# A change to a kernel

A Trainium2 kernel in raw Bass. Each change is traced through the code before it is run; then its result is given, and at the end why.

## The inputs

From the reference program:

~~~python
D_MODEL = 1024
BATCH = 1
SEQ = 256
DEPTH = 1
HEAD_DIM = 64
N_Q_HEADS = 8
N_KV_HEADS = 2
Q_GROUP = N_Q_HEADS // N_KV_HEADS
Q_WIDTH = N_Q_HEADS * HEAD_DIM
KV_WIDTH = N_KV_HEADS * HEAD_DIM
AXIS_DIM = HEAD_DIM // 2
ROPE_THETA = 10000.0
Q_BLOCK = 128
GRID_W = 64
LRU_WIDTH = D_MODEL
LRU_BLOCKS = 16
LRU_BLOCK_W = LRU_WIDTH // LRU_BLOCKS
CONV_WIDTH = 4
CONV_PAD = (1, 2)
RG_C = 8.0
N_BRANCHES = 2
IN_WIDTH = Q_WIDTH + 2 * KV_WIDTH + 2 * LRU_WIDTH + N_BRANCHES * D_MODEL
SPLITS = (Q_WIDTH, Q_WIDTH + KV_WIDTH, Q_WIDTH + 2 * KV_WIDTH,
          Q_WIDTH + 2 * KV_WIDTH + LRU_WIDTH, Q_WIDTH + 2 * KV_WIDTH + 2 * LRU_WIDTH)
N_EXPERTS = 32
TOP_K = 4
D_FF = D_MODEL
SWIGLU_LIMIT = 7.0
SWIGLU_ALPHA = 1.702
DISPATCH_BLOCK = 256
NORM_EPS = 1e-6
kernel_name = 'hybrid_gqa_rglru_moe_encoder'
_drawn_inputs = setup_inputs
def setup_inputs(seed: int = 0) -> dict:
    key = jax.random.key(seed)
    ks = jax.random.split(key, 24)
    f32 = jnp.float32
    nrm = lambda k, shape, fan_in: jax.random.normal(k, shape, f32) * (fan_in ** -0.5)
    small = lambda k, shape: 0.01 * jax.random.normal(k, shape, f32)
    gain = lambda k, shape: 1.0 + 0.05 * jax.random.normal(k, shape, f32)
    u = jax.random.uniform(ks[13], (DEPTH, 2, LRU_WIDTH), f32, 0.9, 0.999)
    s = u ** (1.0 / RG_C)
    lru_lambda = jnp.log(s) - jnp.log1p(-s)
    return {
        'x': jax.random.normal(ks[0], (BATCH, SEQ, D_MODEL), f32),
        'norm1_g': gain(ks[1], (DEPTH, D_MODEL)),
        'w_in': nrm(ks[2], (DEPTH, D_MODEL, IN_WIDTH), D_MODEL),
        'b_in': small(ks[3], (DEPTH, IN_WIDTH)),
        'q_norm_g': gain(ks[4], (DEPTH, HEAD_DIM)),
        'k_norm_g': gain(ks[5], (DEPTH, HEAD_DIM)),
        'conv_w': nrm(ks[6], (DEPTH, CONV_WIDTH, LRU_WIDTH), CONV_WIDTH),
        'conv_b': small(ks[7], (DEPTH, LRU_WIDTH)),
        'lru_wa': nrm(ks[8], (DEPTH, 2, LRU_BLOCKS, LRU_BLOCK_W, LRU_BLOCK_W), LRU_BLOCK_W),
        'lru_ba': small(ks[9], (DEPTH, 2, LRU_BLOCKS, LRU_BLOCK_W)),
        'lru_wi': nrm(ks[10], (DEPTH, 2, LRU_BLOCKS, LRU_BLOCK_W, LRU_BLOCK_W), LRU_BLOCK_W),
        'lru_bi': small(ks[11], (DEPTH, 2, LRU_BLOCKS, LRU_BLOCK_W)),
        'lru_lambda': lru_lambda,
        'w_attn_o': nrm(ks[14], (DEPTH, Q_WIDTH, D_MODEL), Q_WIDTH),
        'w_lru_o': nrm(ks[15], (DEPTH, LRU_WIDTH, D_MODEL), LRU_WIDTH),
        'w_out': nrm(ks[16], (DEPTH, D_MODEL, D_MODEL), D_MODEL),
        'norm2_g': gain(ks[17], (DEPTH, D_MODEL)),
        'w_router': nrm(ks[18], (DEPTH, D_MODEL, N_EXPERTS), D_MODEL),
        'b_router': small(ks[19], (DEPTH, N_EXPERTS)),
        'w_gu': nrm(ks[20], (DEPTH, N_EXPERTS, D_MODEL, 2 * D_FF), D_MODEL),
        'b_gu': small(ks[21], (DEPTH, N_EXPERTS, 2 * D_FF)),
        'w_down': nrm(ks[22], (DEPTH, N_EXPERTS, D_FF, D_MODEL), D_FF),
        'b_down': small(ks[23], (DEPTH, N_EXPERTS, D_MODEL)),
        'final_g': gain(ks[12], (D_MODEL,)),
    }
def setup_inputs(seed=0):
    import zlib
    import numpy as np
    out = dict(_drawn_inputs(seed))
    spreads = {}
    factors = {'q_norm_g': 3.595,
     'k_norm_g': 3.316,
     'lru_ba': 22.193,
     'lru_bi': 13.862,
     'b_gu': 8.0,
     'b_down': 8.0}
    for name, (base, spread) in spreads.items():
        noise = np.random.default_rng([zlib.crc32(name.encode()), seed]).standard_normal(out[name].shape)
        drawn = base * np.exp(spread * noise) if base else spread * noise
        out[name] = __import__('jax').numpy.asarray(drawn.astype(out[name].dtype))
    for name, factor in factors.items():
        out[name] = (out[name] * factor).astype(out[name].dtype)
    return out
~~~

## The kernel

This version passes the check below. Parts that the changes do not touch are left out, as marked.

~~~python
import numpy as np
import concourse.bass as bass
from concourse import mybir
from contextlib import ExitStack
P = 128
D = 1024
TOK = 256
T = TOK // P
KD = D // P
HD = 64
NQ, NKV = 8, 2
NH = NQ + NKV
QW, KVW = NQ * HD, NKV * HD
QKV = QW + 2 * KVW
GRID_W = 64
# ... lines 16 to 19 left out
NE, TOPK = 32, 4
FF = 1024
LIMIT, ALPHA = 7.0, 1.702
BANK = 512
# ... lines 24 to 27 left out
UNROLL = 4
AHEAD = 2
CAP = 64
ROUNDS = TOK // CAP
# ... lines 32 to 36 left out
def encoder_layer(nc, x, consts, squares, rows, pre, w_lru, w_gu, w_down, b_down, out):
# ... lines 38 to 41 left out
    with ctx:
        def sb(name, shape, dt=f32):
            return ctx.enter_context(nc.sbuf_tensor(name, shape, dt))
        def sem(name):
            return ctx.enter_context(nc.semaphore(name))
# ... lines 47 to 112 left out
        pair_out = [lru[:, 5120:6144], lru[:, 6144:7168]]
        sel_next, sel_gate = by_t(lru[:, 7168:7296]), by_t(lru[:, 7296:7552])
        sgT = [by_t(lru[:, 7552:7808]), by_t(lru[:, 7808:8064])]
# ... lines 116 to 137 left out
        x2_cols = lambda t, h: x2[:, t, h * BANK:(h + 1) * BANK].rearrange("p (r q) -> p q r", r=4)
        bdn, gateT = pair_out[1][0:NE, :], sgT[1][0:NE, :, :]
        gv = gub.rearrange("p (j h n) -> p j h n", j=KD, h=2)
        as3 = lambda b: b.rearrange("p (j n) -> p j n", j=KD)
        ps = ctx.enter_context(nc.psum_tensor("ps", [P, 8, BANK], f32))
        def half(bank, h):
            return ps[:, bank, h * TOK:(h + 1) * TOK]
        cst_in, tables_in, sq_in, bias_in, late_in, out_done_dma = (
            sem(n) for n in ("cst_in", "tables_in", "sq_in", "bias_in", "late_in", "out_stored"))
        x_in = [sem(f"x_in{t}") for t in range(T)]
        ident_in, first_half = sem("ident_in"), sem("first_half_in")
        slot_full = [sem(f"slot_full{i}") for i in range(SLOTS)]
        extra_full = [sem(f"extra_full{i}") for i in range(2)]
        half_full = {k: sem(f"half_full{k}") for k in (41, 43, 40)}
        fin_in = sem("fin_g_in")
        router_in = sem("router_weights_in")
        lruw_in = sem("lru_weights_in")
        split_hi, split_lo = sem("chunk_high"), sem("chunk_low")
        h_hi, h_lo = sem("h_high"), sem("h_low")
        lru_free, rec_ok, rec_high, rec_low, attn_high, attn_low = (
            sem(n) for n in ("lru_scaled", "recurrent_ok", "recurrent_high", "recurrent_low", "attn_high", "attn_low"))
        chunk_used = [sem(f"chunk_used{j}") for j in range(PER)]
        gu_done, dn_done = chunk_used[3], chunk_used[5]
        v_step, a_step = sem("v_step"), sem("a_step")
        sq_sum, var_inv, rstd_ok, normed = sem("sq_sum"), sem("var_inv"), sem("rstd_ok"), sem("normed")
        tposed, hT_v = sem("tposed"), sem("hT_v")
        ones_ok, rstd_row, first_high = sem("ones_ok"), sem("rstd_row"), sem("first_h_high")
        group_done, group_read = sem("group_done"), sem("group_read")
        qkv_done, qkv_ok = sem("qkv_done"), sem("qkv_ok")
        conv_ok, conv_half = sem("conv_ok"), sem("conv_half")
        margins = sem("margins")
        gate_ps, gate_read, lru_x, lru_t, lru_w, lru_s, lru_unit = (
            sem(n) for n in ("lru_gate_ps", "lru_gate_read", "lru_exp", "lru_t", "lru_w", "lru_s", "lru_unit"))
        gelu_ok, xT_v, xT_a, wrg_ok, warm_ok = (
            sem(n) for n in ("gelu_ok", "x2T_v", "x2T_a", "router_weights_ok", "warm_ok"))
        tables_ok, scale_ok = sem("rope_tables_ok"), sem("q_scale_ok")
        lam_e, lam_ok, hb_ok = sem("lam_exp"), sem("lam_ok"), sem("half_bias_ok")
        qk_inv, qk_rs, rot_ok, qk_tp, qk_cp = sem("qk_inv"), sem("qk_rs"), sem("rot_ok"), sem("qk_tposed"), sem("qk_copied")
        score_ps, max_ok, exp_ok, prob_ok, pT_ps, pT_ok, pv_ps, attn_ok = (
            sem(n) for n in ("score_ps", "max_ok", "exp_ok", "prob_ok", "probT_ps", "probT_ok", "pv_ps", "attn_ok"))
        branch_ps, merged_ok, mixed_ps, x2_ok = sem("branch_ps"), sem("merged_ok"), sem("mixed"), sem("x2_ok")
        logit_ps, top_ok, ex_ok, mask_ok, rank_ps, gateT_ps, cols_ok, passes_ok, tri_ok = (
            sem(n) for n in ("logit_ps", "top_ok", "top_exp_ok", "mask_ok", "rank_ps", "gateT_ps",
                             "cols_ok", "passes_ok", "tri_ok"))
        sel_ok, xg_ps, xg_cp, xT_ps, xg_ok, gu_v, gu_a, tp_ps, tp_read, sgate_ok, sg_ps, sg_ok = (
            sem(n) for n in ("sel_ok", "xg_ps", "xg_copied", "xgT_ps", "xg_ok", "gu_copied_v", "gu_copied_a", "tp_ps",
                             "tp_read", "sel_gate_ok", "sgT_ps", "sgT_ok"))
        g_ok, sig_ok, u_ok, a1_ok, act_ok, out_ok, y_ok = (
            sem(n) for n in ("g_clamped", "sigmoid_ok", "u_clamped", "gated_ok", "act_ok", "out_ok", "y_ok"))
# ... lines 187 to 193 stand in the diff
        CHUNKS, UNIT = 8, CH // 2
        PLACE = [2 * (c % PAIRS) for c in range(CHUNKS)]
        UNITS = [(8, 0), (8, 1), (9, 0), (9, 1), (10, 0), (10, 1), (11, 0), (11, 1), (13, 0), (13, 1),
                 (12, 0), (12, 1), (14, 0), (14, 1)]
        UNIT_SLOT = [4, 5, 0, 1, 4, 5, 0, 1, LOWS, 4, 5, 0, 1, LOWS]
        UNIT_FREED = [(group_done, 16), (group_done, 16), (group_done, 20), (group_done, 20), (group_done, 26),
                      (group_done, 28), (group_done, 30), (group_done, 32), (gate_ps, 32), (branch_ps, 2),
                      (branch_ps, 3), (branch_ps, 4), (branch_ps, 6), (branch_ps, 7)]
        BR_UNIT, MIX_UNIT = 4, 10
        SLOT_ORDER = [2, 3, 4, 5, 0, 1, LOWS, SLOTS - 1]
        EARLIER = [PLACE.count(s) + UNIT_SLOT.count(s) for s in range(SLOTS - 1)] + [1]
        FREED = {2: (group_done, 24), 4: (branch_ps, KD), 5: (mixed_ps, 1), 0: (mixed_ps, 2), 1: (mixed_ps, 3),
                 LOWS: (mixed_ps, 4)}
        EXTRA = (3, 42)
        HALVES = {41: x_flat, 43: pbuf[:, 0:2048], 40: xr_flat[:, 0:2048]}
        GU_FIRST = [lru[:, 0:1024], lru[:, 5120:6144], lru[:, 2048:3072], lru[:, 3072:4096]]
        SP_UNROLL = 2 * UNROLL
        RING_CHUNKS = [k for k in range(PER * SP_UNROLL) if k not in EXTRA]
        SINGLES = len(RING_CHUNKS) - 2
        def chunk_no(n, j):
            return j if isinstance(n, int) and n == 0 else PER * n - 2 + j
        def step_of(k):
            return (0, k) if k < 4 else divmod(k + 2, PER)
        def slot(s):
            return ring[s]
        CONSUMED = ([(group_done, 4), (group_done, 8), (qkv_done, T), (qkv_done, 2 * T)]
                    + [(group_done, 12)])
        IN_CHUNK, Q_CHUNK = [0, 1, 4, 5, 6, 7], 2
        CAST_V, UNIT_CAST_V = (5,), (2, 3)
        SCORES_AT, VALUES_FROM, VALUES_AT = (16, 19, 22, 25), (19, 22, 25, 28), (21, 23, 26, 29)
        def casts_before(c):
            return 2 * sum(b not in CAST_V for b in range(c))
        WIDTH = [KD * 2 * KVW if c == Q_CHUNK + 1 else CH for c in range(CHUNKS)]
        def low(c):
            return ring_r[PLACE[c]][:, 0:WIDTH[c]]
        def high(c):
# ... lines 230 to 253 left out
        LAST_AFTER = [(nj[0] + (1 if nj[1] < 4 else AHEAD), nj[1]) for nj in (divmod(j - SLOTS, PER) for j in range(2))]
# ... lines 255 to 260 left out
        def _(sp):
# ... lines 262 to 265 left out
            def expert_load(k):
# ... lines 267 to 269 left out
                if i >= SLOTS:
                    n0, j0 = step_of(RING_CHUNKS[i - SLOTS])
                    sp.wait_ge(chunk_used[j0], n0 + 1 if j0 < 4 else n0 + AHEAD)
                elif s in FREED:
# ... lines 274 to 285 left out
            for c in range(1, CHUNKS):
# ... lines 287 to 289 left out
                if c == 1:
                    sp.dma_start(pbuf[:, 0:QKV + HD], rows[0:1, 0:QKV + HD].to_broadcast([P, QKV + HD])
                                 ).then_inc(bias_in, 16)
                    sp.dma_start(gain_k, rows[0:1, QKV + QW:QKV + QW + HD].to_broadcast([P, HD])).then_inc(bias_in, 16)
                    o = QKV + NH * HD
                    sp.dma_start(brt[:, :], rows[0:1, o:o + NE].to_broadcast([P, NE])).then_inc(bias_in, 16)
                if c == 2:
                    sp.dma_start(cst[:, C_COS:C_WR], consts[:, C_COS:C_WR]).then_inc(tables_in, 16)
                    for h in range(2):
                        for b in range(2):
                            of, to = slice(64 * h, 64 * h + 64), slice(b, P, 2)
# ... lines 301 to 343 left out
            n_pass = sp.value_load(passes[0:1, 0:1], min_val=NE, max_val=NE * ROUNDS)
            n_last = sp.value_load(passes[0:1, 1:2], min_val=NE - UNROLL, max_val=NE * ROUNDS - UNROLL)
            def loop_load(n, i, g, e):
                s = SLOT_ORDER[(PER * i - 2 + 2 * g - len(EXTRA)) % SLOTS]
                n0, j0 = divmod(2 * g + 1 - SLOTS, PER)
                sp.wait_ge(chunk_used[j0], sp.snap(n + (i + n0 + (1 if j0 < 4 else AHEAD))))
                sp.dma_start(pair[s // 2][:, :], pair_src(bass.ds(e, 1), g)).then_inc(slot_full[s], 16)
            def last_load(i, j):
                s = SLOT_ORDER[(PER * i - 2 + j - len(EXTRA)) % SLOTS]
                n0, j0 = divmod(j - SLOTS, PER)
                sp.wait_ge(chunk_used[j0], sp.snap(n_last + (i + n0 + (1 if j0 < 4 else AHEAD))))
                e = NE - UNROLL + i
                sp.dma_start(slot(s), expert_src(e if j < 4 else e - 1, j)).then_inc(slot_full[s], 16)
            with sp.Fori(SP_UNROLL, n_last, UNROLL) as n:
                for i in range(UNROLL):
                    e = sp.snap(sp.to_reg((n + i) & (NE - 1)), min_val=0, max_val=NE - 1)
                    e_before = sp.snap(sp.to_reg((n + i - 1) & (NE - 1)), min_val=0, max_val=NE - 1)
                    for g in range(PER // 2):
                        loop_load(n, i, g, e if g < 2 else e_before)
            for i in range(UNROLL):
                for j in range(PER):
                    last_load(i, j)
            for j, (after, used) in enumerate(LAST_AFTER):
                sp.wait_ge(chunk_used[used], sp.snap(n_pass + after))
# ... lines 368 to 370 left out
            for n in range(2 * T):
                t, cols = n // 2, slice((n % 2) * BANK, (n % 2 + 1) * BANK)
# ... lines 373 to 376 left out
        def _(act):
# ... lines 378 to 388 left out
            def split_high(c, parts=range(2)):
# ... lines 390 to 392 left out
                for i in parts:
                    if c == 0:
                        act.wait_ge(*((first_half, 16), landed(0))[i])
                    nc.scalar.activation(high(c)[:, i * w:(i + 1) * w], whole(c)[:, i * w:(i + 1) * w],
                                         ACT.Copy).then_inc(split_hi, 1)
            def unit_split_high(u):
                act.wait_ge(*unit_landed(u))
                nc.scalar.activation(unit_high(u), unit_whole(u), ACT.Copy).then_inc(split_hi, 1)
            def group(i):
# ... lines 402 to 409 left out
                elif i < 16:
# ... lines 411 to 429 left out
            def lru_decay(u, part):
# ... lines 431 to 438 left out
                elif part == 1:
# ... lines 440 to 449 left out
            def copy_qk():
                for j in range(2):
                    act.wait_ge(qk_tp, j + 1)
                    nc.scalar.activation(qT[:, 2 * j:2 * j + 2, :].rearrange("p a n -> p (a n)"), ps[:, j, :],
                                         ACT.Copy).then_inc(qk_cp, 1)
                act.wait_ge(qk_tp, 3)
                nc.scalar.activation(kT[:, :, :].rearrange("p a n -> p (a n)"), ps[:, 2, :], ACT.Copy).then_inc(qk_cp, 1)
# ... lines 457 to 460 left out
            root(1, slice(0, T))
# ... lines 462 to 464 left out
            nc.scalar.activation(hT_hi[:, 0:4], hT[:, 0:4], ACT.Copy).then_inc(first_high, 1)
# ... lines 466 to 506 left out
            def pair_probs(j):
# ... lines 508 to 510 left out
                nc.scalar.activation(pbuf[:, 2 * T * TOK:], ps[:, 2:4, :].rearrange("p b n -> p (b n)"),
                                     ACT.Copy).then_inc(pT_ok, 1)
# ... lines 513 to 515 left out
            def recurrent_high(u):
# ... lines 517 to 519 left out
                nc.scalar.activation(rec_hi[u], xc[:, 4 * u:4 * u + 4, :], ACT.Copy).then_inc(rec_high, 1)
            def attention_high():
                act.wait_ge(attn_ok, NQ // 2)
                nc.scalar.activation(attn_hi, attnT[:, :, :], ACT.Copy).then_inc(attn_high, 1)
# ... lines 524 to 537 left out
            pair_probs(1)
            lru_decay(1, 2)
            pair_exps(2)
            group_pair(22)
            lru_root(1)
            pair_probs(2)
            pair_exps(3)
            group_pair(24)
            recurrent_high(0)
            unit_split_high(4)
            group_pair(26)
            pair_probs(3)
            unit_split_high(5)
            group_pair(28)
            recurrent_high(1)
            attention_high()
            unit_split_high(6)
            group_pair(30)
            load_sqrt_table(2)
            for u in range(7, len(UNITS)):
                unit_split_high(u)
            act.wait_ge(out_ok, 1 + AHEAD)
            act.dma_start(bdn, b_down).then_inc(late_in, 16)
            for t in range(T):
                act.wait_ge(x2_ok, 2 * t + 2)
                nc.scalar.activation(qT_flat, x2[:, t, :], ACT.Square, accum_out=ssum[:, t:t + 1]).then_inc(sq_sum, 1)
                act.wait_ge(tposed, KD + 2 * t + 2)
                nc.scalar.activation(x2T[:, t, 4:8, :].rearrange("p k n -> p (k n)"), ps[:, 5, :],
                                     ACT.Copy).then_inc(xT_a, 1)
                root(2 + t, slice(t, t + 1))
            for t in range(T):
                act.wait_ge(top_ok, t + 1)
                nc.scalar.activation(ex4[:, t, :], top8[:, t, 0:TOPK], ACT.Exp, bias=nmax[:, t:t + 1],
                                     accum_out=esum[:, t:t + 1]).then_inc(ex_ok, 1)
            def at_least(sem_, value):
                act.wait_ge(sem_, value if isinstance(value, int) else act.snap(value))
# ... lines 574 to 585 stand in the diff
                at_least(gu_done, n + 1)
                nc.scalar.activation(gu_sb[:, BANK:2 * BANK], ps[:, 5, :], ACT.Copy).then_inc(gu_a, 1)
                if first:
                    o = QKV + NH * HD + NE
# ... lines 590 to 596 stand in the diff
                step(n, n % UNROLL, n == 0)
            act.wait_ge(passes_ok, 2)
            n_pass = act.value_load(passes[0:1, 0:1], min_val=NE, max_val=NE * ROUNDS)
            n_last = act.value_load(passes[0:1, 1:2], min_val=NE - UNROLL, max_val=NE * ROUNDS - UNROLL)
            with act.Fori(SP_UNROLL, n_last, UNROLL) as n:
                for i in range(UNROLL):
                    step(n + i, i)
# ... lines 604 to 610 stand in the diff
                                     ps[:, 2 * t:2 * t + 2, :], ACT.Square,
                                     accum_out=ssum[:, t:t + 1]).then_inc(sq_sum, 1)
                root(4 + t, slice(t, t + 1))
        @block.vector
        def _(dve):
            steps = [0]
            def link(ins):
                steps[0] += 1
                ins.then_inc(v_step, 1)
                dve.wait_ge(v_step, steps[0])
            def inverse_variance(sums, value):
                dve.wait_ge(sq_sum, value)
                link(nc.vector.tensor_scalar(sums, sums, 1.0 / D, EPS, ALU.mult, ALU.add))
                nc.vector.reciprocal(sums, sums).then_inc(var_inv, 1)
            def rstd_diagonal():
                dve.wait_ge(ident_in, 16)
                dve.wait_ge(rstd_ok, 1)
                for t in range(T):
                    nc.vector.tensor_scalar(diag[:, t * P:(t + 1) * P], ident, rstd[:, t:t + 1], None,
                                            ALU.mult).then_inc(normed, 1)
            def normalized():
                dve.wait_ge(rstd_row, 1)
                link(nc.vector.tensor_copy(rstd_sb, half(*rstd_ps)))
                for k in range(KD):
                    nc.vector.scalar_tensor_tensor(out=hT[:, k, :], in0=half(k // 2, k % 2),
                                                   scalar=cst[:, C_G1 + k:C_G1 + k + 1], in1=rstd_sb,
                                                   op0=ALU.mult, op1=ALU.mult).then_inc(hT_v, 1)
            nc.vector.memset(warm, 1.0).then_inc(warm_ok, 1)
            nc.vector.memset(all_ones, 1.0).then_inc(ones_ok, 1)
            nc.vector.memset(xr[:, :, 0:PAD_L], 0.0)
            nc.vector.memset(xr[:, :, PAD_L + TOK:], 0.0).then_inc(margins, 1)
            dve.wait_ge(cst_in, 16)
            nc.vector.tensor_scalar(hb, hb, 0.5, None, ALU.mult).then_inc(hb_ok, 1)
            nc.vector.tensor_scalar(cst[:, C_LB:C_LB + 32], cst[:, C_LB:C_LB + 32], 0.5, None,
                                    ALU.mult).then_inc(hb_ok, 1)
            inverse_variance(ssum, T)
# ... lines 647 to 735 left out
            sides = ((slice(0, NQ), NQ, cos_q, sin_q), (slice(NQ, NH), NKV, cos_k, sin_k))
            for t in range(T):
                s5 = qk4[:, t].rearrange("p h (a b i) -> p h a b i", a=2, b=2)
                d5 = v3.rearrange("p h (a b i) -> p h a b i", a=2, b=2)
                for hs, n, cos, sin in sides:
# ... lines 741 to 757 left out
            rows = lambda b: b.rearrange("p (d c n) -> p d c n", d=2, c=4)
            def lru_input(u):
                dve.wait_ge(gate_read, 16 * (u + 1))
                for d in range(2):
                    link(nc.vector.scalar_tensor_tensor(out=rows(lruI)[:, d], in0=rows(lruI)[:, d], scalar=1.0,
# ... lines 763 to 770 left out
            def lru_scan(u):
                dve.wait_ge(lru_free, u + 1)
                for c in range(4):
                    for d in range(2):
                        a, b, h = rows(lruA)[:, d, c, :], rows(lruI)[:, d, c, :], rows(lruR)[:, d, c, :]
# ... lines 776 to 780 left out
            def lru_sum(u):
                nc.vector.tensor_tensor(xc[:, 4 * u:4 * u + 4, :], rows(lruR)[:, 0], rows(lruR)[:, 1],
                                        ALU.add).then_inc(lru_unit, 1)
            def recurrent_branch(u):
# ... lines 785 to 787 left out
                cs = slice(4 * u, 4 * u + 4)
                nc.vector.tensor_tensor(xc[:, cs, :], xc[:, cs, :], gelu[:, cs, :], ALU.mult).then_inc(rec_ok, 1)
            def recurrent_low(u):
                dve.wait_ge(rec_high, u + 1)
                cs = slice(4 * u, 4 * u + 4)
# ... lines 793 to 870 left out
            nc.vector.memset(pair_out[1], 0.0).then_inc(out_ok, 1 + AHEAD)
            nc.vector.memset(sgT[1], 0.0).then_inc(zeros, 1)
            nc.vector.memset(sgT[0], 0.0).then_inc(zeros, 1)
# ... lines 874 to 876 left out
            def second_residual(n):
# ... lines 878 to 882 left out
                nc.vector.scalar_tensor_tensor(out=x2_cols(t, h), in0=as_cols(ps[:, n, :]), scalar=0.5,
                                               in1=as_cols(x_sb[:, t, h * BANK:(h + 1) * BANK]), op0=ALU.mult,
# ... lines 885 to 936 left out
            def value(v):
                return v if isinstance(v, int) else dve.snap(v)
# ... lines 939 to 945 left out
            nc.vector.tensor_scalar(passes[:, 1:2], rnd, float(NE), -float(UNROLL), ALU.mult, ALU.add).then_inc(passes_ok, 1)
# ... lines 947 to 951 left out
            nc.vector.tensor_copy(gateT, ps[0:NE, 6, 0:TOK].rearrange("p (t n) -> p t n", t=T)).then_inc(sg_ok, 2)
            dve.wait_ge(cols_ok, ROUNDS - 1)
            dve.wait_ge(mask_ok, T + 1)
            def column(n):
                return slice(n, n + 1) if isinstance(n, int) else bass.ds(dve.snap(n), 1)
# ... lines 957 to 961 left out
            def step(n, i, last=False):
                n1 = value(n + 1)
                if not last:
# ... lines 965 to 968 left out
                    nc.vector.tensor_scalar(sel_gate[:, t, o:o + CAP], slotno[:, 0:CAP], rank_col[:, t, column(n)],
                                            gate[:, t, e], ALU.is_equal, ALU.mult).then_inc(sgate_ok, 1)
                if i % 2 == 1:
                    dve.wait_ge(sg_ps, n1)
                    nc.vector.tensor_copy(sgT[i // 2], ps[:, 6, 0:T * P].rearrange("p (t n) -> p t n", t=T)
                                          ).then_inc(sg_ok, 2)
                dve.wait_ge(gu_done, n1)
                nc.vector.tensor_copy(gu_sb[:, 0:BANK], ps[:, 4, :]).then_inc(gu_v, 1)
                if not last:
                    scale_gathered(n + 1, i + 1)
                dve.wait_ge(tp_ps, n1)
                if isinstance(n, int):
                    bias = cst[:, C_BGU + 16 * n:C_BGU + 16 * (n + 1)]
                else:
                    bias = cst[:, bass.ds(dve.snap((n & (NE - 1)) * 16) + C_BGU, 16)]
                tp0 = 6 if isinstance(n, int) and n == 0 else 4
                nc.vector.tensor_tensor(gub.rearrange("p (j n) -> p j n", j=16),
                                        ps[:, tp0:tp0 + 2, :].rearrange("p b (j n) -> p (b j) n", n=CAP),
                                        bias.unsqueeze(2).to_broadcast([P, 16, CAP]), ALU.add).then_inc(tp_read, 1)
                dve.wait_ge(tp_read, n1)
                nc.vector.tensor_scalar(gv[:, :, 0, :], gv[:, :, 0, :], LIMIT, None, ALU.min).then_inc(g_ok, 1)
                nc.vector.tensor_scalar(gv[:, :, 1, :], gv[:, :, 1, :], LIMIT, -LIMIT, ALU.min, ALU.max).then_inc(u_ok, 1)
                dve.wait_ge(g_ok, n1)
                dve.wait_ge(u_ok, n1)
                nc.vector.scalar_tensor_tensor(out=gv[:, :, 1, :], in0=gv[:, :, 1, :], scalar=1.0, in1=gv[:, :, 0, :],
                                               op0=ALU.add, op1=ALU.mult).then_inc(a1_ok, 1)
                dve.wait_ge(a1_ok, n1)
                dve.wait_ge(sig_ok, n1)
                nc.vector.tensor_tensor(actT[i % 2], gv[:, :, 1, :], as3(sig), ALU.mult).then_inc(act_ok, 1)
            select(1)
            for n in range(SP_UNROLL):
                step(n, n % UNROLL)
            n_pass = dve.value_load(passes[0:1, 0:1], min_val=NE, max_val=NE * ROUNDS)
            n_last = dve.value_load(passes[0:1, 1:2], min_val=NE - UNROLL, max_val=NE * ROUNDS - UNROLL)
            with dve.Fori(SP_UNROLL, n_last, UNROLL) as n:
                for i in range(UNROLL):
# ... lines 1005 to 1012 stand in the diff
                dve.wait_ge(rstd_ok, 4 + t)
                for h in range(2):
                    cols = slice(h * BANK, (h + 1) * BANK)
                    nc.vector.scalar_tensor_tensor(out=x_sb[:, t, cols], in0=ps[:, 2 * t + h, :], scalar=rstd[:, t:t + 1],
                                                   in1=fin_g[:, cols], op0=ALU.mult, op1=ALU.mult).then_inc(fin_ok, 1)
        @block.gpsimd
        def _(pool):
            pool.wait_ge(bias_in, 48)
            pool.wait_ge(tables_in, 16)
            halves = lambda b: b.rearrange("p t (a b i) -> p t a b i", a=2, b=2)
            cos_in, sin_in = (cst[:, o:o + T * HD].rearrange("p (t d) -> p t d", t=T) for o in (C_COS, C_SIN))
            for gain, cos, sin in ((gain_q, cos_q, sin_q), (gain_k, cos_k, sin_k)):
                nc.gpsimd.tensor_tensor(cos, cos_in, gain.unsqueeze(1).to_broadcast([P, T, HD]),
                                        ALU.mult).then_inc(tables_ok, 1)
                other = gain.rearrange("p (a b i) -> p a b i", a=2, b=2)
                for b in range(2):
                    nc.gpsimd.tensor_tensor(halves(sin)[:, :, :, b], halves(sin_in)[:, :, :, b],
                                            other[:, :, 1 - b].unsqueeze(1).to_broadcast([P, T, 2, HD // 4]),
                                            ALU.mult).then_inc(tables_ok, 1)
        @block.tensor
        def _(pe):
            def chunk_in(c):
                pe.wait_ge(split_lo, c + 1)
            def product(dst, sides, start=True, stop=True, ahead=()):
                for q, (a, b) in enumerate(((0, 0), (1, 0), (0, 1))):
                    for signal, value in (ahead[q] if ahead else ()):
                        pe.wait_ge(signal, value)
                    for k, (st, mv) in enumerate(sides):
                        ins = nc.tensor.matmul(dst, st[a], mv[b], start=start and q == 0 and k == 0,
                                               stop=stop and q == 2 and k == len(sides) - 1)
                return ins
            def chunk(c, k):
                return [b.rearrange("p (k n) -> p k n", k=k) for b in (high(c), low(c))]
            def unit(u, k):
                return [b.rearrange("p (k n) -> p k n", k=k) for b in (unit_high(u), unit_low(u))]
            def transposes(rows):
                for t in range(T):
                    pe.wait_ge(x_in[t], 16)
                    for k in range(KD):
                        o = (k % 2) * TOK + t * P
                        ins = nc.tensor.transpose(ps[:, k // 2, o:o + P], rows[:, t, k::KD], ident)
                        if t == T - 1:
                            ins.then_inc(tposed, 1)
            def rstd_rows():
                pe.wait_ge(ones_ok, 1)
                for t in range(T):
                    pe.wait_ge(normed, t + 1)
                    cols = slice(t * P, (t + 1) * P)
                    ins = nc.tensor.matmul(half(*rstd_ps)[:, cols], all_ones, diag[:, cols], start=True, stop=True)
                ins.then_inc(rstd_row, 1)
            def group(i):
# ... lines 1064 to 1074 left out
                cols = slice((i % per) * P, (i % per + 1) * P)
# ... lines 1076 to 1113 left out
            for part in range(2):
# ... lines 1115 to 1117 left out
                for t in range(T):
                    toks = slice(t * P, (t + 1) * P)
# ... lines 1120 to 1140 left out
            def scores(j):
                if j >= 1:
                    pe.wait_ge(exp_ok, 2 * T * j)
                for t in range(T):
                    for a in range(2):
                        rs = slice(64 * a, 64 * a + 64)
                        ins = nc.tensor.matmul(ps[:, a, t * TOK:(t + 1) * TOK], qT[rs, j, t * P:(t + 1) * P],
                                               kT[rs, 2 * j // (NQ // NKV), :], start=True, stop=True)
# ... lines 1149 to 1186 left out
            def branches(g):
                first = 12 * g
                if g >= 2:
                    pe.wait_ge(merged_ok, g - 1)
                w = [[b[:, q % BLOCKS, :] for b in w_br[q // BLOCKS]] for q in range(first, first + 12)]
                recurrent = [(w[k], (rec_hi[k // 4][:, k % 4, :], rec_lo[:, k, :])) for k in range(KD)]
                attention = [(w[KD + k], (attn_hi[:, k, :], attn_lo[:, k, :])) for k in range(4)]
                u = BR_UNIT + (first + KD - 1) // BLOCKS
# ... lines 1195 to 1204 left out
                u = BR_UNIT + (first + 11) // BLOCKS
# ... lines 1206 to 1208 left out
            def mix_bank(n, c):
                w = unit(MIX_UNIT + c // 2, 2)
                toks, o = slice(n // 2 * P, (n // 2 + 1) * P), (n % 2) * BANK
                return product(ps[:, n, :], [((merged_hi[:, c, toks], merged_lo[:, c, toks]),
                                              [b[:, c % 2, o:o + BANK] for b in w])],
# ... lines 1214 to 1236 left out
            def second_transposes(t):
# ... lines 1238 to 1240 left out
                for k in range(KD):
                    o = (k % 4) * P
                    bank = 4 + 2 * t if k < 4 else 5
                    ins = nc.tensor.transpose(ps[:, bank, o:o + P], x2[:, t, k * P:(k + 1) * P], ident)
# ... lines 1245 to 1285 left out
            def at_least(sem_, value):
                pe.wait_ge(sem_, value if isinstance(value, int) else pe.snap(value))
            def gather_tile(t):
                for h in range(2):
                    ins = nc.tensor.matmul(ps[64 * h:64 * h + 64, 7, :], sel_next[:, t, :],
                                           x2[:, t, h * BANK:(h + 1) * BANK], start=(t == 0), stop=(t == T - 1))
                return ins
            def gather(n):
                at_least(sel_ok, n * T + T)
# ... lines 1295 to 1297 left out
            def gathered_transposes(n):
                at_least(xg_cp, n + 1)
# ... lines 1300 to 1302 left out
            def scatter(pair, n, opens=False, last=False):
                return nc.tensor.matmul(ps[:, n, :], sgT[pair][:, n // 2, :],
                                        pair_out[pair][:, (n % 2) * BANK:(n % 2 + 1) * BANK], start=opens, stop=last)
            def ring_ready(c, n, i, single):
# ... lines 1307 to 1311 left out
                if isinstance(n, int) or c % 2 == 0:
                    at_least(slot_full[s], before + 16 * (EARLIER[s] + c // SLOTS + 1))
                elif single:
# ... lines 1315 to 1318 left out
            def gate_up(n, i, j, single=False):
                c = chunk_no(n, j) if isinstance(n, int) else j - 2
                if isinstance(n, int) and c == EXTRA[0]:
                    pe.wait_ge(extra_full[0], 16 * len(GU_FIRST))
                elif isinstance(n, int) and c == EXTRA[1]:
                    pe.wait_ge(extra_full[1], 16)
                    rows = [late[:, r * 2048:(r + 1) * 2048] for r in range(2)]
                else:
                    s = ring_ready(c, n, i, single)
                    rows = [slot(s)[:, r * 2048:(r + 1) * 2048] for r in range(2)]
                    if isinstance(n, int) and c in HALVES:
                        pe.wait_ge(half_full[c], 16)
                        rows[1] = HALVES[c]
                for r in range(2):
                    k = 2 * j + r
                    for b in range(2):
                        for side in range(2):
                            o = side * FF + b * BANK
                            if isinstance(n, int) and c == EXTRA[0]:
                                w = GU_FIRST[2 * r + side][:, b * BANK:(b + 1) * BANK]
                            else:
                                w = rows[r][:, o:o + BANK]
                            ins = nc.tensor.matmul(ps[64 * side:64 * side + 64, 4 + b, :], xgT[i % 2][:, k, :], w,
                                                   start=(k == 0), stop=(k == KD - 1))
                ins.then_inc(chunk_used[j], 1)
            def down_rows(i, s, j, r, bank=6):
                w = slot(s).rearrange("p (r n) -> p r n", r=4)
                k = 4 * j + r
                for side in range(2):
                    ins = nc.tensor.matmul(ps[64 * side:64 * side + 64, bank, :], actT[(i - 1) % 2][:, k, :],
                                           w[:, r, side * BANK:(side + 1) * BANK], start=(k == 0), stop=(k == KD - 1))
                return ins
            def down_chunk(n, i, j, single):
                return ring_ready(PER * n - 2 + 4 + j if isinstance(n, int) else 2 + j, n, i, single)
            def down(n, i, s, j, rows=range(4)):
                for r in rows:
                    ins = down_rows(i, s, j, r)
                ins.then_inc(chunk_used[4 + j], 1 + AHEAD if isinstance(n, int) and n == 1 else 1)
            def step(n, i, first=False, last=False, single=False):
                at_least(xg_ok, n + 1)
                second = isinstance(n, int) and n == 1
                if not first and not second:
                    at_least(tp_read, n)
                gate_up(n, i, 0, single)
                if second:
# ... lines 1364 to 1370 stand in the diff
                    for t in range(T):
                        ins = nc.tensor.transpose(ps[:, 6, t * P:(t + 1) * P], sel_gate[:, t, :], ident)
                    ins.then_inc(sg_ps, 2)
# ... lines 1374 to 1383 stand in the diff
                if isinstance(n, int) and n >= UNROLL:
                    residual_in_bank(n - UNROLL)
                if not first:
                    at_least(act_ok, n)
                    if i % 2 == 1:
                        at_least(sg_ok, n + 3)
                    at_least(out_ok, n * 2 + 1)
                    s = down_chunk(n, i, 0, single)
                    down_rows(i, s, 0, 0)
                at_least(gu_v, n + 1)
                at_least(gu_a, n + 1)
                if first:
                    pe.wait_ge(sg_ok, 2)
                for j in range(KD):
                    if first and j == 4:
                        pe.wait_ge(xg_ok, 2)
                    bank = (6 if first else 4) + j // 4
                    ins = nc.tensor.transpose(ps[:, bank, j % 4 * P:(j % 4 + 1) * P], gu_sb[:, j::KD], ident)
                ins.then_inc(tp_ps, 1)
                if not first:
                    down(n, i, s, 0, range(1, 4))
                    down(n, i, down_chunk(n, i, 1, single), 1)
            pe.wait_ge(sel_ok, 1)
            gather_tile(0)
            keep_warm(7)
            ranks(1)
            keep_warm(6)
            pe.wait_ge(sel_ok, T)
            gather_tile(1).then_inc(xg_ps, 1)
            keep_warm(6)
            gathered_transposes(0)
            pe.wait_ge(mask_ok, T + 1)
            for t in range(T):
                ins = nc.tensor.transpose(ps[0:NE, 6, t * P:(t + 1) * P], gate[:, t, :], ident)
            ins.then_inc(gateT_ps, 1)
            keep_warm(3)
            step(0, 0, True)
            pe.wait_ge(late_in, 16)
            for n in range(1, SP_UNROLL):
                step(n, n % UNROLL)
            n_pass = pe.value_load(passes[0:1, 0:1], min_val=NE, max_val=NE * ROUNDS)
            n_last = pe.value_load(passes[0:1, 1:2], min_val=NE - UNROLL, max_val=NE * ROUNDS - UNROLL)
            with pe.Fori(SP_UNROLL, n_last, UNROLL) as n:
                for i in range(UNROLL):
                    step(n + i, i)
# ... lines 1429 to 1443 stand in the diff
    parts = [w_in[:, :, o:o + 512], w_in[:, :, o + 512:o + 1024], w_in[:, :, 0:QW]]
    gates = np.zeros((2, P, 4, 4, P), np.float32)
    for m, w in enumerate((a["lru_wa"][0, 0], a["lru_wi"][0, 0], a["lru_wa"][0, 1], a["lru_wi"][0, 1])):
        for r in range(2):
            rs = slice(64 * r, 64 * r + 64)
            gates[:, rs, m, :, rs] = w[r::2].reshape(2, 4, 64, 64).transpose(0, 2, 1, 3)
    kv = w_in[:, :, QW:QKV].reshape(P, -1)
    kv = np.concatenate([kv, np.zeros((P, CH - kv.shape[1]), np.float32)], axis=1)
    rest = [w_in[:, :, o + 1024 + 512 * i:o + 1536 + 512 * i] for i in range(6)]
    mix = [w.transpose(1, 0, 2) for w in a["w_out"][0].reshape(2, 4, P, D)]
    both = np.concatenate([a["w_lru_o"][0], a["w_attn_o"][0]]).reshape(12, P, KD, P).transpose(1, 2, 0, 3)
    both = both.reshape(P, 3, CH).transpose(1, 0, 2)
    chunks = parts + [kv] + rest + [both[0], both[1], mix[0], both[2], mix[1]]
    pre = np.stack([np.ascontiguousarray(c).reshape(P, CH) for c in chunks])
    chan = lambda v: v.reshape(-1, P).T
    rows = TOK // GRID_W
    f32 = np.float32
    inv = THETA ** (-np.arange(0, HD // 2, 2, dtype=f32) / (HD // 2))
    row = np.repeat(np.arange(rows), GRID_W).astype(f32)
    colm = np.tile(np.arange(GRID_W), rows).astype(f32)
    ang_r, ang_c = row[:, None] * inv[None], colm[:, None] * inv[None]
    cos = np.concatenate([np.cos(ang_r)] * 2 + [np.cos(ang_c)] * 2, axis=1).astype(f32)
    sin = np.concatenate([-np.sin(ang_r), np.sin(ang_r), -np.sin(ang_c), np.sin(ang_c)], axis=1).astype(f32)
    tiles = lambda t: t.reshape(T, P, HD).transpose(1, 0, 2).reshape(P, -1)
    lb = np.concatenate([chan(a[k][0, d]) for d in range(2) for k in ("lru_ba", "lru_bi")], axis=1)
    bgu = a["b_gu"][0].reshape(NE, 2, P, KD).transpose(2, 0, 3, 1).reshape(P, -1)
    wr = a["w_router"][0].reshape(P, KD * NE)
    consts = np.concatenate([
        a["norm1_g"][0].reshape(P, KD), a["norm2_g"][0].reshape(P, KD), chan(a["b_in"][0][QKV:]),
        *[chan(a["conv_w"][0, j]) for j in range(TAPS)], chan(a["conv_b"][0]), lb,
        chan(a["lru_lambda"][0, 0]), chan(a["lru_lambda"][0, 1]), tiles(cos), tiles(sin), bgu, wr], axis=1)
    squares = np.stack([np.eye(P), np.triu(np.ones((P, P)), 1), np.ones((P, P)),
                        np.tile(np.arange(CAP), (P, P // CAP))], axis=1).astype(f32)
    one_row = np.concatenate([a["b_in"][0][:QKV], np.tile(a["q_norm_g"][0], NQ), np.tile(a["k_norm_g"][0], NKV), a["b_router"][0],
                              a["final_g"]])[None]
    return {"x": a["x"].reshape(TOK, D), "consts": consts, "squares": squares, "rows": one_row, "pre": pre,
# ... lines 1480 to 1495 left out
~~~

## The check

Each version is built for the chip and then run in the instruction-level simulator with its race detector on. The run must end, and the outputs must be finite and agree with the reference within bounds. A version can fail by a data race, a semaphore race, a deadlock, NaN or inf, wrong values, a read of memory that it has not written, or a refusal by the build. The simulator fills memory that was never written with NaN and refuses most reads of bytes that still belong to an earlier tile.

## Change 1, to the kernel above

~~~diff
--- before.py
+++ after.py
@@ -187,7 +187,9 @@
         fin_ok, zeros = sem("fin_ok"), sem("zeros_ok")
         mix_part = sem("mix_part")
         last_in = [sem(f"last_quarter_in{r}") for r in range(8)]
-        last_out = sem("last_out_v")
+        last_out, both_halves = sem("last_out_v"), sem("last_sel_both_halves")
+        out_30, out_31 = pair_out[0][:, 0:BANK], pair_out[0][:, BANK:2 * BANK]
+        HALF_COLS = BANK // 2
         block = ctx.enter_context(nc.Block())
         gu_pair = w_gu.rearrange("e (g p r) n -> e g p (r n)", g=2, r=4)
         dn_pair = w_down.rearrange("e (p r) n -> e p (r n)", r=KD)
@@ -574,12 +576,12 @@
             def gathered_copy(n):
                 at_least(xg_ps, n + 1)
                 nc.scalar.activation(xg_sb, ps[:, 7, :], ACT.Copy).then_inc(xg_cp, 1)
-            def down_copy(n, i, bank=6, sides=range(2)):
+            def down_copy(n, i):
                 at_least(dn_done, n + 1 + AHEAD)
                 rs = slice(64 * (i % 2), 64 * (i % 2) + 64)
-                for side in sides:
+                for side in range(2):
                     nc.scalar.activation(pair_out[i // 2 % 2][rs, side * BANK:(side + 1) * BANK],
-                                         ps[64 * side:64 * side + 64, bank, :], ACT.Copy).then_inc(out_ok, 1)
+                                         ps[64 * side:64 * side + 64, 6, :], ACT.Copy).then_inc(out_ok, 1)
             def step(n, i, first=False, last=False):
                 if not last:
                     gathered_copy(n + 1)
@@ -590,7 +592,10 @@
                     act.dma_start(fin_g, rows[0:1, o:o + D].to_broadcast([P, D])).then_inc(fin_in, 16)
                 at_least(g_ok, n + 1)
                 nc.scalar.activation(as3(sig), gv[:, :, 0, :], ACT.Sigmoid, scale=ALPHA).then_inc(sig_ok, 1)
-                if not first:
+                if last:
+                    at_least(dn_done, n + AHEAD)
+                    nc.scalar.activation(out_30, ps[:, 6, :], ACT.Copy).then_inc(out_ok, 2)
+                elif not first:
                     down_copy(n - 1, (i - 1) % UNROLL)
             gathered_copy(0)
             for n in range(SP_UNROLL):
@@ -604,7 +609,8 @@
             for i in range(UNROLL):
                 step(n_last + i, i, last=i == UNROLL - 1)
             load_sqrt_table(3)
-            down_copy(n_pass - 1, UNROLL - 1, 4, [0])
+            act.wait_ge(dn_done, act.snap(n_pass + AHEAD))
+            nc.scalar.activation(out_31[:, 0:HALF_COLS], ps[:, 4, 0:HALF_COLS], ACT.Copy).then_inc(out_ok, 1)
             for t in range(T):
                 act.wait_ge(y_ok, 2 * t + 2)
                 nc.scalar.activation(lruA[:, t * D:(t + 1) * D].rearrange("p (b n) -> p b n", b=2),
@@ -1005,8 +1011,13 @@
                     step(n + i, i)
             for i in range(UNROLL):
                 step(n_last + i, i, last=i == UNROLL - 1)
+            dve.wait_ge(sg_ok, dve.snap(n_pass + 2))
+            dve.wait_ge(gu_done, dve.snap(n_pass + 0))
+            link(nc.vector.tensor_copy(sgT[0][0:64], sgT[1][0:64]))
+            link(nc.vector.tensor_copy(sgT[0][64:128], sgT[1][0:64]))
+            nc.vector.tensor_copy(sgT[1][0:64], sgT[1][64:128]).then_inc(both_halves, 1)
             dve.wait_ge(dn_done, dve.snap(n_pass + AHEAD))
-            nc.vector.tensor_copy(pair_out[1][64:128, BANK:2 * BANK], ps[64:128, 4, :]).then_inc(last_out, 1)
+            nc.vector.tensor_copy(out_31[:, HALF_COLS:], ps[:, 4, HALF_COLS:]).then_inc(last_out, 1)
             dve.wait_ge(fin_in, 16)
             for t in range(T):
                 inverse_variance(ssum[:, t:t + 1], 2 * T + t + 1)
@@ -1364,7 +1375,8 @@
                     at_least(tp_read, 1)
                 if not last:
                     gather(n + 1)
-                gate_up(n, i, 1, single)
+                if not last:
+                    gate_up(n, i, 1, single)
                 if i % 2 == 1:
                     at_least(sgate_ok, n * T + T)
                     at_least(out_ok, n * 2 + 1)
@@ -1374,10 +1386,12 @@
                     opens = isinstance(n, int) and n == 1
                     scatter(1 - i // 2, 0, opens)
                     scatter(1 - i // 2, 1, opens)
-                gate_up(n, i, 2, single)
+                gate_up(n, i, 1 if last else 2, single)
                 if i % 2 == 1:
                     scatter(1 - i // 2, 2, opens)
                     scatter(1 - i // 2, 3, opens)
+                if last:
+                    gate_up(n, i, 2, single)
                 gate_up(n, i, 3, single)
                 if not last:
                     gathered_transposes(n + 1)
@@ -1429,15 +1443,23 @@
             for i in range(UNROLL):
                 step(n_last + i, i, last=i == UNROLL - 1, single=True)
             pe.wait_ge(act_ok, pe.snap(n_pass))
+            def side_scatter(sel, rows, t, side, last=False):
+                rs = slice(64 * side, 64 * side + 64)
+                return nc.tensor.matmul(ps[:, 2 * t + side, :], sel[rs, t, :], rows[rs, :], start=False, stop=last)
             for j in range(2):
                 for r in range(4):
+                    if j == 1 and r == 2:
+                        pe.wait_ge(both_halves, 1)
+                        pe.wait_ge(out_ok, pe.snap(n_pass * 2 + 1))
+                        for n in range(2 * T):
+                            side_scatter(sgT[0], out_30, n // 2, n % 2)
                     pe.wait_ge(last_in[4 * j + r], 16)
                     ins = down_rows(0, LAST_SLOTS[j], j, r, 4)
             ins.then_inc(dn_done, 1)
             pe.wait_ge(out_ok, pe.snap(n_pass * 2 + 2))
             pe.wait_ge(last_out, 1)
             for n in range(2 * T):
-                scatter(1, n, last=True).then_inc(y_ok, 1)
+                side_scatter(sgT[1], out_31, n // 2, n % 2, True).then_inc(y_ok, 1)
 def _layouts(a):
     w_in = a["w_in"][0].reshape(P, KD, -1)
     o = QKV
~~~

### Trace

**Step 1. The hunks.**
1. New semaphore `both_halves`; views `out_30`, `out_31` = columns 0:512 and 512:1024 of `pair_out[0]`; `HALF_COLS` = 256.
2. ACT `down_copy` loses `bank` and `sides`; it always reads bank 6, both sides.
3. ACT last step: waits `dn_done`, copies `ps[:, 6, :]` to `out_30`, `out_ok` += 2.
4. ACT tail: waits `dn_done`, copies `ps[:, 4, 0:256]` to `out_31[:, 0:256]`, `out_ok` += 1.
5. DVE tail: waits `sg_ok`, `gu_done`; three copies among `sgT[0]`, `sgT[1]`, then `both_halves`; after `dn_done`, copies `ps[:, 4, 256:512]` to `out_31[:, 256:]`.
6. PE last step: `gate_up(1)` skipped before the odd block.
7. PE last step: `gate_up(1)` and `gate_up(2)` placed around scatters 2 and 3.
8. PE tail: `side_scatter` on 64-row slices into banks 0 to 3; waits `both_halves`, `out_ok`.

**Step 2. PE order in the last step.** Take `n_pass` = 32, so `n_last` = 28 and the last step is n = 31, i = 3. The order becomes `gate_up(0)`, bank-6 transposes, scatters 0 and 1 of pair `1 - 3//2` = 0, `gate_up(1)`, scatters 2 and 3, `gate_up(2)`, `gate_up(3)`. Each j runs once, in order, so `start` at k = 0 and `stop` at k = 7 stand, and `chunk_used[0..3]` each get one increment, as before. The scatters write banks 0 to 3, `gate_up` banks 4 and 5: disjoint.

**Step 3. Counts of `dn_done` (`chunk_used[5]`).** `down` at n = 1 adds `1 + AHEAD` = 3; each later step adds 1. After PE step n the value is n + 2; after step 31 it is 33; the tail's `ins.then_inc(dn_done, 1)` makes 34. ACT's last step waits `n + AHEAD` = 33, the same as the old `down_copy(30)` wait of 30 + 1 + 2. ACT's tail waits `n_pass + AHEAD` = 34, the old 31 + 1 + 2. DVE's tail waits 34, unchanged. All are reachable.

**Step 4. Counts of `out_ok`.** The memset gives 3; each `down_copy` gives 2. After copies of experts 0..m the value is 2m + 5: PE step 2 waits 5 (expert 0), step 31 waits 63 (expert 29). The `out_30` copy adds 2, making 65 = `n_pass * 2 + 1`, the new PE wait. The tail copy adds 1, making 66 = `n_pass * 2 + 2`. The counts agree. Can PE's wait for 65 block? It needs `dn_done` 33, given in step 31, earlier in PE's stream. No cycle.

**Step 5. Does the `out_30` write overtake the last readers of `pair_out[0]`?** The readers are the step-31 scatters of pair 0 (experts 28, 29). The Trainium skill, page "TensorE: Matmul & The Clock Gate", states that matmuls start and end in program order. `dn_done` 33 rides on the last `down` matmul of step 31, after those scatters. The copy waits for 33, so the overwrite follows the reads. `out_31` waits for 34, later still. Bank 6 is not written by PE after step 31, since the tail uses bank 4.

**Step 6. The `sgT` shuffle.** `sg_ok` is 2 after `gateT`, plus 2 for each odd step 1..31, so 34 = `n_pass + 2` after the step-31 copy into `sgT[1]`; the read of `sgT[1]` is guarded. Does the write of `sgT[0]` race its readers? They are the step-31 scatters of pair 0, all issued before `gate_up(3)`, whose increment brings `gu_done` to 32 = `n_pass`; DVE waits for that. `sgT[1]` was last read by PE in step 29. The two `link` calls order the copies, so both reads of `sgT[1][0:64]` finish before it is overwritten. Each copy has one SBUF input, so none of them can be the first instruction of the two-input quadrant hang.

**Step 7. Values.** `sgT[1]` rows 0:64 appear to be expert 30's slots and rows 64:128 expert 31's, matching the rows `down_copy` gave `pair_out[1]`; the line defining `o` is left out. After the shuffle `sgT[0]` holds expert 30 in both halves and `sgT[1]` holds expert 31 in both. `down_rows` puts side 0 on partitions 0:64 and side 1 on 64:128, and `out_30 = ps[:, 6, :]` keeps that layout. `side_scatter` pairs `sel[rs, t, :]` [64, 128] with `rows[rs, :]` [64, 512] into bank `2*t + side`, the bank the old `scatter(1, n)` used. Both operands start at the same partition. The arithmetic is consistent, and every byte read is written first.

**Step 8. Row tiles in `side_scatter`.** Consecutive matmuls use row tile 0 (banks 0, 2) and row tile 64 (banks 1, 3). Each bank is written by one row tile only in the tail, so different row tiles do not meet in one bank. PE waits `both_halves` before `out_30`'s scatters, and that wait also precedes the final four.

**Step 9. The two tail reads of bank 4.** ACT: `act.wait_ge(dn_done, act.snap(n_pass + AHEAD))`, then `nc.scalar.activation(out_31[:, 0:HALF_COLS], ps[:, 4, 0:HALF_COLS], ...)`. DVE: `dve.wait_ge(dn_done, dve.snap(n_pass + AHEAD))`, then `nc.vector.tensor_copy(out_31[:, HALF_COLS:], ps[:, 4, HALF_COLS:])`. Both are released by the same increment, `dn_done` 34. Both cover partitions 0:128 of bank 4, all four quadrants.

What did the old code do? ACT read `ps[0:64, 4, :]` (side 0, quadrants 0 and 1) and DVE read `ps[64:128, 4, :]` (quadrants 2 and 3): same bank, disjoint quadrants. The change turns a split by partition into a split by column.

Does anything order the two reads? DVE's preceding waits are `sg_ok`, `gu_done`, `v_step` and `dn_done`; none is incremented by ACT's copy, which signals only `out_ok`. ACT's copy waits only on `dn_done`; `last_out` is waited on by PE alone. No edge exists in either direction.

The Trainium skill, page "PSUM — Partial Sum Buffer", states that two different engines on one bank and quadrant at once raise `PSUM_COLLISION`, a ScalarE read with a VectorE read included, and also on disjoint columns; only different quadrants or banks run clean. The two reads are therefore a bank conflict, present for every value of `n_pass`.

**Step 10. Remaining places.** The SBUF writes into `out_31` are disjoint column halves, and PE reads them after `out_ok` 66 and `last_out` 1. PE's tail writes into bank 4 follow `act_ok` 32, which comes after DVE's step-31 read of banks 4 and 5 (`tp_read`). ACT's read of bank 6 and PE's tail writes touch different banks. No new space is allocated; one semaphore is added.

**Step 11. Forecast.** Counts, values and the write-after-read hazards on `pair_out[0]` and `sgT` close in steps 3 to 8. The one open fault is the unordered ScalarE and VectorE reads of bank 4 on the same quadrants, missing an ordering edge on every schedule. The expected first failure is a PSUM bank conflict reported as a data race; a pass would need the detector to accept read against read on disjoint columns.

Verdict before the run: it fails with a data race (chance of passing: 14 in 100).

### Result

The version failed with a data race.

~~~text
PsumBankConflict: PSUM bank conflict (core 0): Activation READ(ps) and the earlier DVE READ(ps) both use PSUM bank 4, partitions 0-31, and nothing orders them: the earlier instruction is DVE instruction #650 and engine Activation is only synchronized with DVE instructions through #649.
Prior Instruction I-2094 : DVE TensorCopy wait:S[chunk_used5]>=R[DVE_tmp_2084] out=[dt.float32@lru_set+5888:[[8192, 128], [1, 256]]] in=[dt.float32@ps_set+2304:[[4096, 128], [1, 256]]]  update:S[last_out_v]++1
Current Instruction I-920 : ACT Activation wait:S[chunk_used5]>=R[Activation_tmp_917] out=[dt.float32@lru_set+5632:[[8192, 128], [1, 256]]] in=[dt.float32@ps_set+2048:[[4096, 128], [1, 256]], 0, 1, 0] func=ActivationFunctionType.Copy  update:S[out_ok]++1
~~~

## Trying a fix

Step 9 found this. The current ACT I-920 reads `ps_set+2048`, `ps[:, 4, 0:HALF_COLS]`; the prior DVE I-2094, instruction #650, reads `+2304`, `ps[:, 4, HALF_COLS:]`. ACT is synchronized only through #649. Splitting at row 64 gives disjoint quadrants without making either copy wait.

~~~diff
--- before.py
+++ after.py
@@ -190,5 +190,4 @@
         last_out, both_halves = sem("last_out_v"), sem("last_sel_both_halves")
         out_30, out_31 = pair_out[0][:, 0:BANK], pair_out[0][:, BANK:2 * BANK]
-        HALF_COLS = BANK // 2
         block = ctx.enter_context(nc.Block())
         gu_pair = w_gu.rearrange("e (g p r) n -> e g p (r n)", g=2, r=4)
@@ -611,5 +610,5 @@
             load_sqrt_table(3)
             act.wait_ge(dn_done, act.snap(n_pass + AHEAD))
-            nc.scalar.activation(out_31[:, 0:HALF_COLS], ps[:, 4, 0:HALF_COLS], ACT.Copy).then_inc(out_ok, 1)
+            nc.scalar.activation(out_31[0:64, :], ps[0:64, 4, :], ACT.Copy).then_inc(out_ok, 1)
             for t in range(T):
                 act.wait_ge(y_ok, 2 * t + 2)
@@ -1018,5 +1017,5 @@
             nc.vector.tensor_copy(sgT[1][0:64], sgT[1][64:128]).then_inc(both_halves, 1)
             dve.wait_ge(dn_done, dve.snap(n_pass + AHEAD))
-            nc.vector.tensor_copy(out_31[:, HALF_COLS:], ps[:, 4, HALF_COLS:]).then_inc(last_out, 1)
+            nc.vector.tensor_copy(out_31[64:128, :], ps[64:128, 4, :]).then_inc(last_out, 1)
             dve.wait_ge(fin_in, 16)
             for t in range(T):
~~~

ACT touches quadrants 0 and 1 of bank 4, DVE quadrants 2 and 3. Together they still fill all of `out_31`, and PE still waits for `out_ok` 66 and `last_out` 1 before reading it, so counts and values stand. No semaphore or space is added. The remaining risk is a second fault hidden by the first, in the `sgT` copies or in `side_scatter` with its 64-row operands; steps 6 to 8 hold there, so a pass is likely. Chance of passing: 87 in 100.

The patched version passed the check.

The run passed, so the simulator no longer finds an unordered shared quadrant in bank 4; the patched version was not run on a chip. The patch cures the fault and adds no ordering. It gives up only the column split of bank 4; both copies may still overlap. The `sgT` shuffle, the `out_30` scatters and `side_scatter` passed together, none tested alone. The printed code shows no other place to mend.

## Why change 1 failed

The rule that decides the case comes from the Trainium skill, page "PSUM — Partial Sum Buffer": two engines must not access one bank and 32-partition quadrant at once, and disjoint columns do not help. Before the change, the split of bank 4 at partition 64 protected these copies, although nothing ordered them. On a chip, where the reads overlap, the page gives `PSUM_COLLISION`, status 1004 and mostly wrong read data (not run for this kernel).

The trace in hindsight. Step 9 decided it, with the common release at `dn_done` 34 for `n_pass` = 32. The run settles the doubt in step 11: the detector rejects read against read on disjoint columns. Step 7 rested on the left-out line that defines `o`. The patched version keeps the `sgT` shuffle, `side_scatter` and the counts 33, 34, 65 and 66, so its pass supports steps 3 to 8 in the simulator only. The trace named no second fault, and the run showed none.

To carry over. When the evacuation of one PSUM bank is divided between ScalarE and VectorE with no wait between them, check that the two reads cover different 32-partition quadrants. A split by column within the same partitions collides where the reads overlap in time, even though both engines only read.
